# A change to a kernel

A Trainium2 kernel in raw Bass. Each change is traced through the code before it is run; then its result is given, and at the end why.

## The inputs

From the reference program:

~~~python
D_MODEL = 2048
BATCH = 1
SEQ = 512
DEPTH = 1
GRID_W = 64
CTX_LEN = 256
EPS = 1e-6
A_HEADS = 8
A_DK = 128
A_DV = 128
A_W = A_HEADS * A_DV
A_CONV = 5
A_CHUNK = 64
B_HEADS = 8
B_KV = 2
B_HD = 128
B_W = B_HEADS * B_HD
Q_BLOCK = 128
ROPE_THETA = 10000.0
CONV_CH = 2 * A_HEADS * A_DK + A_W
IN_COLS = 2 * A_HEADS * A_DK + 2 * A_W + 4 * A_HEADS + 2 * B_W + 2 * B_KV * B_HD + 2 * D_MODEL
kernel_name = 'hybrid_gdn_gqa_dit_block'
_drawn_inputs = setup_inputs
def setup_inputs(seed: int = 0) -> dict:
    key = jax.random.key(seed)
    ks = jax.random.split(key, 18)
    f32 = jnp.float32
    nrm = lambda k, shape, s: jax.random.normal(k, shape, f32) * s
    dt = jnp.exp(jax.random.uniform(ks[9], (DEPTH, 2, A_HEADS), f32,
                                    minval=float(np.log(1e-3)), maxval=float(np.log(1e-1))))
    return {
        'x': nrm(ks[0], (BATCH, SEQ, D_MODEL), 1.0),
        'c': nrm(ks[1], (BATCH, D_MODEL), 1.0),
        'ctx': nrm(ks[2], (BATCH, CTX_LEN, D_MODEL), 1.0),
        'c_ctx': nrm(ks[3], (D_MODEL,), 1.0),
        'w_mod': nrm(ks[4], (DEPTH, D_MODEL, 3 * D_MODEL), 0.5 * D_MODEL ** -0.5),
        'b_mod': nrm(ks[5], (DEPTH, 3 * D_MODEL), 0.01),
        'norm_w': 1.0 + nrm(ks[6], (DEPTH, D_MODEL), 0.02),
        'w_in': nrm(ks[7], (DEPTH, D_MODEL, IN_COLS), D_MODEL ** -0.5),
        'conv_w': nrm(ks[8], (DEPTH, A_CONV, CONV_CH), A_CONV ** -0.5),
        'a_log': jnp.log(jax.random.uniform(ks[10], (DEPTH, 2, A_HEADS), f32, minval=1.0, maxval=16.0)),
        'dt_bias': dt + jnp.log(-jnp.expm1(-dt)),
        'a_norm_w': 1.0 + nrm(ks[11], (DEPTH, A_DV), 0.02),
        'q_norm_w': 1.0 + nrm(ks[12], (DEPTH, B_HD), 0.02),
        'k_norm_w': 1.0 + nrm(ks[13], (DEPTH, B_HD), 0.02),
        'w_proj_a': nrm(ks[14], (DEPTH, A_W, D_MODEL), A_W ** -0.5),
        'w_proj_b': nrm(ks[15], (DEPTH, B_W, D_MODEL), B_W ** -0.5),
        'w_out': nrm(ks[16], (DEPTH, D_MODEL, D_MODEL), D_MODEL ** -0.5),
    }
def setup_inputs(seed=0):
    import zlib
    import numpy as np
    out = dict(_drawn_inputs(seed))
    spreads = {}
    factors = {'ctx': 5.595,
     'c_ctx': 4.62,
     'b_mod': 8.0,
     'norm_w': 8.0,
     'a_log': 2.847,
     'a_norm_w': 8.0,
     'q_norm_w': 8.0,
     'k_norm_w': 8.0}
    for name, (base, spread) in spreads.items():
        noise = np.random.default_rng([zlib.crc32(name.encode()), seed]).standard_normal(out[name].shape)
        drawn = base * np.exp(spread * noise) if base else spread * noise
        out[name] = __import__('jax').numpy.asarray(drawn.astype(out[name].dtype))
    for name, factor in factors.items():
        out[name] = (out[name] * factor).astype(out[name].dtype)
    return out
~~~

## The kernel

This version passes the check below. Parts that the changes do not touch are left out, as marked.

~~~python
from contextlib import ExitStack
import numpy as np
import concourse.bass as bass
from concourse import mybir
P = 128
DM = 2048
SEQ = 512
CTX = 256
TOK = SEQ + CTX
HEADS = 8
CONV = 5
KV = 2
HD = 128
KT = DM // P
LT = SEQ // P
CT = CTX // P
NT = LT + CT
# ... lines 18 to 23 left out
IDENT, LE, GE, GT, LT_, ONES, EYE32, NEG32 = 0, 128, 256, 384, 512, 640, 768, 800
SEL = NEG32 + 64
NCONST = SEL + 8
def shape_constants():
# ... lines 28 to 35 left out
    consts = np.concatenate(parts, axis=1).astype(np.float32)
    assert consts.shape == (P, NCONST)
    tok = np.arange(SEQ)
    inv = ROPE_THETA ** (-np.arange(HD // 4) / (HD // 4))
# ... lines 40 to 46 stand in the diff
        own.append([dict(g=len(groups), kind=kind, k0=k0, nk=per_piece, col=col, width=width)
                    for k0 in range(0, more.get("kt", KT), per_piece)])
        groups.append(dict(kind=kind, col=col, width=width, **more))
    for j in range(4):
        group("mod", 512 * j, 512, 2, j=j, scale=0)
        group("mod", DM + 512 * j, 512, 2, j=j, scale=1)
# ... lines 53 to 62 left out
    for m in range(16):
        group("pa", 128 * m, 128, 8, m=m, kt=8)
    for j in range(8):
        group("merge", 256 * j, 256, 4, j=j, kt=8)
# ... lines 67 to 69 left out
    for i, p in enumerate(p for g in own[:8] for p in g):
        pieces.append(p)
        if i in EARLY:
            group_of, quarter = EARLY[i]
            pieces.append(own[8 + group_of][quarter])
    pieces += [own[9][2], own[8][3], own[9][3]]
    pieces += [p for g in own[10:] for p in g]
    for gi, g in enumerate(groups):
        at = [n for n, p in enumerate(pieces) if p["g"] == gi]
        g["first"], g["last"] = at[0], at[-1]
        g["late"] = {9: 2, 10: 1}.get(gi, 0)
    assert len(pieces) == sum(len(g) for g in own)
    return groups, pieces
def scan_plan():
    at, end = {}, 0
    def slot(at_kk, **what):
        at.setdefault(at_kk, []).append(what)
    items = []
    for tile in (LT, LT + 1, 0, 3, 1, 2):
        for half in range(2):
# ... lines 90 to 96 stand in the diff
    pairs, n_slots = [], 0
    fwd = [LT, LT + 1] + list(range(LT))
    bwd = [LT + 1, LT] + list(range(LT))[::-1]
    for step in range(NT):
        for half in range(2):
            lat, last = step >= CT, step == NT - 1
            kinds = ["couple5", "ks", "correct5"] + (["qs"] if lat else [None])
            kinds += ["couple6", None, "correct6", None, "z", None]
            kinds += ["az"] * lat + ([None] if last else ["kz"])
            pr = dict(tiles=(fwd[step], bwd[step]), half=half, lat=lat, last=last, at=end, first=n_slots)
# ... lines 107 to 109 left out
            for m, k in enumerate(kinds):
# ... lines 111 to 118 left out
def build(nc, x, c, ctx, c_ctx, w_mod, b_mod, norm_w, w_in, conv_w, a_log, dt_bias, a_norm_w, q_norm_w,
# ... lines 120 to 122 left out
    GROUPS, PIECES = projection_plan()
    UNITS, PAIRS, AT_KK, KK_END, N_SLOTS = scan_plan()
    N_UNITS, N_LAT = len(UNITS), sum(u["lat"] for u in UNITS)
    NP = len(PIECES)
    CONVS = [g for g in GROUPS if g["kind"] == "conv"]
    ITEMS = [dict(what=g["what"], head=2 * g["pair"] + j, g=gi, j=j) for gi, g in enumerate(CONVS) for j in (0, 1)]
    G_CONV0 = [g["kind"] for g in GROUPS].index("conv")
    G_AB = G_CONV0 + len(CONVS)
    MODS = [g for g in GROUPS if g["kind"] == "mod"]
    PAS = [gi for gi, g in enumerate(GROUPS) if g["kind"] == "pa"]
    G_BKV = G_AB + 1
    GATES = [gi for gi, g in enumerate(GROUPS) if g["kind"] == "gate"]
    BQS = [gi for gi, g in enumerate(GROUPS) if g["kind"] == "bq"]
    OUTS = [gi for gi, g in enumerate(GROUPS) if g["kind"] == "out"]
# ... lines 137 to 139 left out
    N_MERGE0 = GROUPS[PAS[-1]]["last"] + 1
    N_OUT0 = GROUPS[OUTS[0]]["first"]
    N_FIN = N_GATE0 + 1 + -(-KK_END // 4)
    assert N_FIN + 15 <= N_BQ0, N_FIN - N_BQ0
    whole = [p["kind"] in ("mod", "ab") for p in PIECES]
    parts_made = np.cumsum([not w for w in whole]).tolist()
    SPLIT = [n for n in range(NP) if not whole[n]]
    mods_made = np.cumsum([p["kind"] == "mod" for p in PIECES]).tolist()
    MOD_AT = [n for n in range(NP) if PIECES[n]["kind"] == "mod"]
    EARLY_AT = [MOD_AT[m] + 1 for m in EARLY]
    BEFORE_LAST = {MOD_AT[m - 6 + 2 * kk]: (MOD_AT[m] + 1, kk) for m in EARLY for kk in range(3)}
    SPLIT_AT = [n - 1 for n in range(NP)]
    for m in EARLY:
        SPLIT_AT[MOD_AT[m] + 1] = MOD_AT[m - 8]
    SPLIT_AT[MOD_AT[63] + 2] = MOD_AT[59]
    LOADS = []
    for n in range(NP):
        if n not in EARLY_AT and n != MOD_AT[63] + 2:
            LOADS.append(n)
        LOADS += [MOD_AT[m] + 1 for m in EARLY if n == MOD_AT[m - 8]]
        LOADS += [MOD_AT[63] + 2] * (n == MOD_AT[61])
    assert sorted(LOADS) == list(range(NP))
    RING_AT = [n for n in range(NP) if PIECES[n]["kind"] != "mod"]
# ... lines 163 to 169 stand in the diff
    H_PARTS_AT = [a + 1 for a in H_AT[:-1]] + [H_AT[-1]]
    def slots_at(n, q):
        return AT_KK.get(4 * (n - N_GATE0 - 1) + q, []) if N_GATE0 < n < N_BQ0 else []
    base = 16512
    A_CONST, A_SMALL, A_RING = 0, 6688, 11104
    A_MASKS = 4 * NCONST
    A_X64 = A_MASKS + 1024
    assert A_X64 + 1024 <= A_SMALL
    A_H = A_RING + 24576
    A_C = A_H + 65536
    A_G = A_C + 32768
    A_T = A_G + 65536
    def at(name, shape, off, dt=f32):
        return nc.alloc_sbuf_tensor_at(name, shape, dt, offset=base + off)
    consts = at("consts", [P, NCONST], A_CONST)
# ... lines 185 to 195 left out
    stat = small("stat", [P, 16])
# ... lines 197 to 203 left out
    DEC = small("decays", [P, NT * 2, 3, 8])
# ... lines 205 to 217 left out
    h_hi = at("h_hi", [P, KT, SEQ], A_H, f32r)
    h_lo = at("h_lo", [P, KT, SEQ], A_H + 32768, f32r)
    A_MODS = [A_H + 24576, A_H + 28672, A_H + 57344, A_H + 61440, A_C + 12288, A_C + 28672]
    raw_mod = [at(f"w_raw_mod{i}", [P, 1024], a) for i, a in enumerate(A_MODS)]
    RING_MOD = len(raw_mod)
# ... lines 223 to 229 stand in the diff
    modv = at("mod_vec", [P, 2, KT, 2], A_T + 9216)
    mrow = at("mod_rows", [P, 512], A_T + 9728)
    G_Q, G_K, G_V, G_O = A_G, A_G + 16384, A_G + 32768, A_G + 49152
    qT = at("qT", [P, HEADS, SEQ], G_Q)
# ... lines 234 to 243 left out
    LL = at("L", [P, 2, 4, P], A_C)
# ... lines 245 to 248 left out
    DD = [at(f"decay{d}", [P, 4, P], A_C + 20480 + 2048 * d) for d in (0, 1)]
    DIAG = at("L_diagonal", [P, 2, 4, 32], A_C + 24576)
    UPPER = at("L_upper", [P, 4, 32], A_C + 25600)
    YY, RR, ZZ = ([at(f"{n}{d}", [P, 4, P], A_C + 12288 + 4096 * o + 2048 * d) for d in (0, 1)]
                  for o, n in enumerate(("invT", "resid", "zval")))
    XC = [at(f"inv32{d}", [P, 4, 32], A_C + 24576 + 512 * d) for d in (0, 1)]
    YC = [at(f"inv32T{d}", [P, 4, 32], A_C + 25600 + 512 * d) for d in (0, 1)]
# ... lines 256 to 302 left out
    with ExitStack() as stack:
        PS = stack.enter_context(nc.psum_tensor("psum", [P, 8 * 512], f32))
        sems = {}
        def S(name):
            if name not in sems:
                sems[name] = stack.enter_context(nc.semaphore(name))
            return sems[name]
        def bank(b, n=512, off=0):
            return PS[:, b * 512 + off:b * 512 + off + n]
        def bank4(b, w=128):
            return PS[:, b * 512:b * 512 + 4 * w].rearrange("p (u n) -> p u n", u=4)
        def other32(b):
            return PS[:, b * 512 + 128:b * 512 + 256].rearrange("p (u n) -> p u n", u=4)
        ident = consts[:, IDENT:IDENT + P]
# ... lines 317 to 324 left out
        HALF_BLOCKS = [[(64 * b + 32 * d, 64 * b + 32 * (1 - d)) for b in (0, 1)] for d in (0, 1)]
# ... lines 326 to 384 left out
        def _(sp):
            def load_unit(p):
                pr = PAIRS[p]
                for d in (0, 1):
                    sp.wait_ge(S("block_out"), 16 * (pr["items"][d] // 4 + 1))
                    if p:
                        sp.wait_ge(S(f"gp{d}"), PAIRS[p - 1]["correct5"] + 1)
                        sp.wait_ge(S("diag"), 2 * p)
                    dst = (XC, YC)[d][d]
                    sp.dma_start(dst[:], block_out[pr["items"][d], 4 * d:4 * d + 4].rearrange("u p j -> p u j")).then_inc(
                        S("inv_in"), 16)
            def load_L(p):
                pr = PAIRS[p]
                for d in (0, 1):
                    if p:
                        sp.wait_ge(S(f"gp{d}"), PAIRS[p - 1]["couple6"] + 1)
                    sp.dma_start(LL[:, d].rearrange("p u n -> p (u n)"), l_scr[pr["items"][d], :, d, :]).then_inc(
                        S("l_in"), 16)
            def load_k_rows(p):
                pr = PAIRS[p]
                for d in (0, 1):
                    if p:
                        sp.wait_ge(S(f"gp{d}"), PAIRS[p - 1]["kz"] + 1)
                    sp.dma_start(KR[:, d].rearrange("p u n -> p (u n)"), kr_scr[pr["items"][d], :, d, :]).then_inc(
                        S("k_rows_in"), 16)
            def load_scores(p):
                pr = PAIRS[p]
                for d in (0, 1):
                    if PAIRS[p - 1]["lat"]:
                        sp.wait_ge(S(f"gp{d}"), PAIRS[p - 1]["az"] + 1)
                    li = UNITS[pr["items"][d]]["li"]
                    sp.dma_start(AT[:, d].rearrange("p u n -> p (u n)"), at_scr[li, :, d, :]).then_inc(
                        S("scores_in"), 16)
            def scan_transfers(kk):
                for u in UNITS:
                    i = u["i"]
                    if kk == u["at"] + 2:
                        sp.wait_ge(S("k_rows"), i + 1)
                        sp.dma_start(kr_scr[i], KR[:].rearrange("p d u n -> p d (u n)")).then_inc(S("k_rows_out"), 16)
                    if kk == u["at"] + 4:
# ... lines 425 to 431 stand in the diff
                    if u["lat"] and kk == u["at"] + 10:
                        for d in (0, 1):
                            sp.wait_ge(S("scoresT"), 2 * u["li"] + d + 1)
                        sp.dma_start(at_scr[u["li"]], AT[:].rearrange("p d u n -> p d (u n)")).then_inc(
                            S("scores_out"), 16)
                if kk == PAIRS[0]["at"] - 6:
                    sp.wait_ge(S("block_in"), 16 * N_UNITS)
                    sp.wait_ge(S("diagonal"), N_UNITS)
                    load_unit(0)
                    sp.wait_ge(S("l_out"), 16 * N_UNITS)
                    load_L(0)
                    sp.wait_ge(S("k_rows_out"), 16 * N_UNITS)
                    load_k_rows(0)
                    sp.wait_ge(S("scores_out"), 16 * N_LAT)
                for p, pr in enumerate(PAIRS[:-1]):
                    after = PAIRS[p + 1]
                    if kk == pr["at_correct5"] + 1:
                        load_unit(p + 1)
                    if kk == pr["at_couple6"] + 1:
                        load_L(p + 1)
                    if after["lat"] and kk == pr["at_z"] + 2:
                        load_scores(p + 1)
# ... lines 454 to 463 stand in the diff
                    m = mods_made[n] - 1
                    before = MOD_AT[m - RING_MOD] if m >= RING_MOD else None
                else:
                    r = n - mods_made[n]
                    before = RING_AT[r - 2] if r >= 2 else None
                if before is not None:
                    if whole[before]:
                        sp.wait_ge(S("w_used"), before + 1)
                    else:
                        sp.wait_ge(S("w_hi"), parts_made[before])
                        sp.wait_ge(S("w_lo"), parts_made[before])
                place, loaded, _ = raw_of(n)
                sp.dma_start(part3(place, p), src_of(p)).then_inc(loaded, 16)
                for q in range(4):
                    scan_transfers(4 * (n - 3 - N_GATE0 - 1) + q)
            for t in range(LT):
                sp.wait_ge(S("out_ready"), 12 + t + 1)
                sp.dma_start(out[0, t * P:(t + 1) * P, 1536:2048], ost[t][:]).then_inc(S(f"out_last{t}"), 16)
            for i in range(4):
                sp.wait_ge(S(f"out_dma{i}"), 16 * 3)
# ... lines 484 to 494 stand in the diff
            for i in range(2):
                pool.memset(rawc[i][:], 0.0).then_inc(S("zeroed"), 1)
            pool.wait_ge(S("prep"), 1)
            pool.wait_ge(S("w_used"), N_GATE0)
            def decay_rhs(u):
                for d in (0, 1):
                    col = unit_col(d, u["tile"], 4 * u["half"])
                    m = (GT, LT_)[d]
                    mask = consts[:, m:m + P].unsqueeze(1).to_broadcast([P, 4, P])
                    if u["i"]:
                        pool.wait_ge(S("decay_mm"), 2 * u["i"])
                    for part_t, g_t in ((GMH, g_hi), (GML, g_lo)):
                        ins = pool.tensor_tensor(part_t[d][:], mask,
                                                 g_t[:, col:col + 4].bitcast(f32).unsqueeze(2).to_broadcast([P, 4, P]), ALU.mult)
                    ins.then_inc(S("decay_rhs"), 1)
            def mask_scores(u):
                for d in (0, 1):
                    m = (GE, LE)[d]
                    pool.wait_ge(S("decayed"), 2 * u["li"] + d + 1)
                    pool.tensor_tensor(DD[d][:], DD[d][:], consts[:, m:m + P].unsqueeze(1).to_broadcast([P, 4, P]),
# ... lines 515 to 524 left out
            def block_steps(k0, k1):
                for k in range(k0, k1):
                    outer = OUTER[:, 0:(31 - k) * k].rearrange("p (r j) -> p r j", j=k)
                    below = BL[:, k + 1:32, 0:k]
                    pool.tensor_tensor(outer, BL[:, k + 1:32, k:k + 1].to_broadcast([P, 31 - k, k]),
                                       BL[:, k:k + 1, 0:k].to_broadcast([P, 31 - k, k]), ALU.mult).then_inc(S("block_steps"), 1)
# ... lines 531 to 594 left out
            for j in range(4):
                pool.wait_ge(S("zeroed"), 6 + j + 1)
                pool.dma_start(gsum[j][0:1, :], b_mod[0:1, 2 * DM + 512 * j:2 * DM + 512 * j + 512]).then_inc(S("gsum_bias"), 16)
# ... lines 598 to 640 left out
        def _(act):
            link = [0]
            def ln(ins):
                link[0] += 1
                ins.then_inc(S("act_chain"), 1)
                act.wait_ge(S("act_chain"), link[0])
# ... lines 647 to 652 left out
                if i >= 2:
                    act.wait_ge(S("w_used"), SPLIT[i - 2] + 1)
                act.activation(part(whi[i % 2], p), part(place, p), ACT.Copy).then_inc(S("w_hi"), 1)
            def x_square(t):
# ... lines 657 to 663 stand in the diff
            def x_columns(t):
                for q4 in range(4):
                    n = 4 * t + q4
                    act.wait_ge(S("xt_ready"), n + 1)
                    act.activation(xnT[:, 4 * q4:4 * q4 + 4, t * P:(t + 1) * P], bank4(n % 4), ACT.Copy).then_inc(
                        S("xt_evac"), 1)
# ... lines 670 to 674 left out
            def conv_raw(ci):
                it = ITEMS[ci]
                g = CONVS[it["g"]]
                act.wait_ge(S("w_used"), g["last"] + 1)
# ... lines 679 to 683 left out
                lat = act.activation(rawc[ci % 2][:, 2:2 + SEQ], bank(b0 + it["j"]), ACT.Copy)
                if it["what"] == "q":
                    lat.then_inc(S("conv_raw"), 1)
# ... lines 687 to 689 left out
            def conv_silu(ci):
# ... lines 691 to 697 left out
                dst = qT if it["what"] == "q" else kTl
                ln(act.activation(dst[:, h, :], a[:, 0:SEQ], ACT.Silu))
# ... lines 700 to 702 left out
                act.activation(a[:, 0:SEQ], dst[:, h, :], ACT.Square).then_inc(S("item_ready"), 1)
            def prepare(slot):
# ... lines 705 to 716 left out
                elif k == "decay":
                    for d in (0, 1):
                        act.wait_ge(S("decay_mm"), 2 * i + d + 1)
                        if i:
                            act.wait_ge(S("L"), 2 * i)
                        if u["li"]:
                            act.wait_ge(S("scoresT_mm"), 2 * u["li"])
                        act.activation(DD[d][:], bank4(4 + 2 * d), ACT.Exp).then_inc(S("decay"), 1)
                elif k == "at":
                    for d in (0, 1):
# ... lines 727 to 729 left out
                        act.activation(AT[:, d], bank4(4 + 2 * d), ACT.Copy).then_inc(S("scoresT"), 1)
# ... lines 731 to 744 left out
            def scan(slot):
# ... lines 746 to 748 left out
                for d in (0, 1):
                    ps = bank4(4 + 2 * d + slot["i"] % 2)
# ... lines 751 to 757 left out
                    elif k == "z":
                        act.wait_ge(S(f"gp{d}"), slot["i"] + 1)
                        act.activation(ZZ[d][:], ps, ACT.Copy).then_inc(done, 1)
            def bq_rows(j):
                act.wait_ge(S("w_used"), GROUPS[BQS[j]]["last"] + 1)
# ... lines 763 to 767 left out
            def square(i, src):
                act.activation(sqj[:], src, ACT.Square, accum_out=ssq_a[:, i:i + 1]).then_inc(S("qk_ssq"), 1)
# ... lines 770 to 773 left out
                act.wait_ge(S("bq_evac"), 4 * (j + 1))
                for t in tiles:
                    for h in range(4):
                        square(16 * j + 4 * t + h, bqr[:, t, (4 * j + h) * P:(4 * j + h + 1) * P])
# ... lines 778 to 783 stand in the diff
            for n in range(N_PA0):
                for m in range(NP):
# ... lines 786 to 797 stand in the diff
                        if gi:
                            act.wait_ge(S("mod_cols_mm"), gi)
                        act.activation(mrow[:], bank(6 + gi % 2), ACT.Copy).then_inc(S("mod_rows"), 1)
                for j in range(4):
# ... lines 802 to 807 left out
                if 0 <= r < LT:
                    for h in range(HEADS):
# ... lines 810 to 812 left out
                        act.activation(sqj[:], o_acc[:, r, h * P:(h + 1) * P], ACT.Square,
                                       accum_out=ssq_o[:, k:k + 1]).then_inc(S("o_ssq"), 1)
# ... lines 815 to 827 left out
                if n == GROUPS[BQS[0]]["last"] + 1:
                    bq_rows(0)
                if n == GROUPS[BQS[0]]["last"] + 2:
                    q_squares(0, *range(LT))
                    qk_std(2, 0, 16)
                for gi, g in enumerate(CONVS):
                    e = n - g["last"] - g["late"]
# ... lines 835 to 839 left out
                if n == GROUPS[G_BKV]["first"] + 4:
                    act.wait_ge(S("w_used"), GROUPS[G_AB]["last"] + 1)
# ... lines 842 to 861 left out
                if n == N_GATE0:
                    g = GROUPS[G_BKV]
                    for t in range(NT):
                        if t == 0:
                            act.wait_ge(S("w_used"), g["last"] + 1)
# ... lines 867 to 904 left out
            def att_exp(i):
# ... lines 906 to 908 left out
                act.activation(probs[i % 2][:], PS[:, (i % 2) * 1024:(i % 2) * 1024 + TOK], ACT.Exp,
                               bias=nmax[:, i:i + 1], scale=HD ** -0.5, accum_out=rsum[:, i:i + 1]).then_inc(
# ... lines 911 to 945 left out
        def _(dve):
            link = [0]
            def ln(ins):
                link[0] += 1
                ins.then_inc(S("dve_chain"), 1)
                dve.wait_ge(S("dve_chain"), link[0])
# ... lines 952 to 961 left out
            for d, m in enumerate((LE, GE)):
                dve.tensor_copy(tri_r[d][:], consts[:, m:m + P]).then_inc(S("triangles"), 1)
            dve.wait_ge(S("rowsT"), 1)
            dve.tensor_copy(cols[:], bank(0, 97)).then_inc(S("cols"), 1)
            def x_var(t):
                dve.wait_ge(S("x_ssq"), t + 1)
                dve.tensor_scalar(stat[:, t:t + 1], stat[:, t:t + 1], 1.0 / DM, EPS, ALU.mult, ALU.add).then_inc(
                    S("x_var"), 1)
# ... lines 970 to 976 stand in the diff
                k0 = 4 * g["j"]
                dve.wait_ge(S("mod_cols_mm"), gi + 1)
                src = bank(6 + gi % 2, 8).rearrange("p (k v) -> p k v", v=2)
                off = 48 + 16 * g["scale"] + k0
                b = cols[:, off:off + 4].unsqueeze(2).to_broadcast([P, 4, 2])
                dst = modv[:, g["scale"], k0:k0 + 4, :]
                if not g["scale"]:
                    dve.tensor_tensor(dst, src, b, ALU.add).then_inc(S("mod_evac"), 1)
                    return
                dve.tensor_tensor(dst, src, b, ALU.add).then_inc(S("mod_evac"), 1)
                dve.wait_ge(S("mod_evac"), gi + 1)
                ln(dve.scalar_tensor_tensor(out=dst, in0=dst, scalar=1.0,
                                            in1=cols[:, 32 + k0:36 + k0].unsqueeze(2).to_broadcast([P, 4, 2]),
                                            op0=ALU.add, op1=ALU.mult))
            def h_columns(j):
                dve.wait_ge(S("xt_evac"), 4 * NT)
                for k in range(4 * j, 4 * j + 4):
                    for v, (a0, a1) in enumerate(((0, SEQ), (SEQ, TOK))):
# ... lines 995 to 1021 left out
                            ins.then_inc(S("conv_done"), 1)
            def v_rows(ci):
                h = ITEMS[ci]["head"]
                dve.wait_ge(S("item_pe"), ci + 1)
# ... lines 1026 to 1045 stand in the diff
                if k == "gram":
                    dve.wait_ge(S("gram_mm"), i + 1)
                    for d in (0, 1):
# ... lines 1049 to 1068 stand in the diff
                    src, dst = ((XC, YC), (YC, XC))[d]
                    dve.transpose(dst[d][:].rearrange("p u n -> p (u n)"), src[d][:].rearrange("p u n -> p (u n)")).then_inc(
                        S("inv32"), 1)
            def scan(slot):
# ... lines 1073 to 1077 left out
                for d in (0, 1):
                    tile = pr["tiles"][d]
                    b = 4 + 2 * d + slot["i"] % 2
                    ps = bank4(b)
# ... lines 1082 to 1085 left out
                    if k == "couple6":
                        r0 = 64 * d
                        dve.tensor_copy(PM[r0:r0 + 64], bank4(b, 64)[r0:r0 + 64]).then_inc(done, 1)
                    elif k == "couple5":
                        for c0, _ in HALF_BLOCKS[d]:
                            ins = dve.tensor_copy(PM[c0:c0 + 32, :, 0:32], bank4(b, 32)[c0:c0 + 32])
                        ins.then_inc(done, 1)
                    elif k == "correct6":
                        r0, c0 = 64 * d, 64 * (1 - d)
                        dve.tensor_scalar(YY[d][r0:r0 + 64, :, c0:c0 + 64], bank4(b, 64)[r0:r0 + 64], -1.0, None,
                                          ALU.mult).then_inc(S(f"gy{d}"), 1)
                    elif k == "correct5":
                        if p == 0:
                            dve.wait_ge(S("zeroed"), 6)
                        for c0, r0 in HALF_BLOCKS[d]:
                            dve.tensor_scalar(YY[d][c0:c0 + 32, :, r0:r0 + 32], bank4(b, 32)[c0:c0 + 32], -1.0, None, ALU.mult)
                        c0, r0 = HALF_BLOCKS[d][d]
                        dve.tensor_scalar(X64[r0:r0 + 32, :, c0 % 64:c0 % 64 + 32], other32(b)[r0:r0 + 32], -1.0, None,
                                          ALU.mult).then_inc(done, 1)
                    elif k == "ks":
# ... lines 1106 to 1111 left out
                    elif k == "qs":
                        first = p < 2 * CT + 4
                        for u in range(4):
                            h = 4 * half + u
                            o, decay = o_acc[:, tile, h * P:(h + 1) * P], DEC[:, tile * 2 + d, 0, h:h + 1]
# ... lines 1117 to 1134 left out
            def out_rows(j):
                if j < 3:
                    dve.wait_ge(S("w_used"), GROUPS[OUTS[j]]["last"] + 1)
# ... lines 1138 to 1206 left out
            def modg_sums(q):
# ... lines 1208 to 1211 left out
                for kk in range(2):
                    k = MODG[q]["k0"] + kk
                    if kk or q >= 4:
                        dve.wait_ge(S("modg_used"), 2 * q + 1 if kk else 2 * q - 6)
# ... lines 1216 to 1390 left out
        def _(pe):
            pe.wait_ge(S("const_in"), 16)
            pe.wait_ge(S("rows_in"), 80)
            pe.transpose(bank(0, 97), rows[:], ident[0:97, 0:97]).then_inc(S("rowsT"), 1)
            def x_transposes(t):
                pe.wait_ge(S("xn"), t + 1)
                for q4 in range(4):
                    n = 4 * t + q4
                    if n >= 4:
# ... lines 1400 to 1406 stand in the diff
                for q in range(4):
                    ins = pe.matmul(bank(b, 2, 2 * q), rows_t[:, q * P:(q + 1) * P], consts[:, SEL:SEL + 2], start=True, stop=True)
                ins.then_inc(S(f"{name}_cols_mm"), 1)
            def item_work(ci):
# ... lines 1411 to 1413 left out
                if it["what"] == "v":
                    if ci > 8:
                        pe.wait_ge(S("v_evac"), ci - 8)
                    for t in range(LT):
                        pe.transpose(bank4(6)[:, t, :], a[:, t * P:(t + 1) * P], ident)
                    for t in range(CT):
                        ins = pe.transpose(bank(7, P, 128 + t * P), a[:, 516 + t * P:516 + (t + 1) * P], ident)
# ... lines 1421 to 1429 left out
            def three(out_ap, lhs, rhs, first, last, shared=False):
# ... lines 1431 to 1433 left out
                return pe.matmul(out_ap, ll, rh, start=False, stop=last, skip_group_check=shared)
            def prepare(slot):
# ... lines 1436 to 1438 left out
                if k == "kt":
# ... lines 1440 to 1447 left out
                elif k == "decay":
                    for d in (0, 1):
                        pe.wait_ge(S("decay_rhs"), 2 * i + d + 1)
                        if i:
                            pe.wait_ge(S("decay"), 2 * i)
# ... lines 1453 to 1455 left out
                        pe.matmul(bank4(4 + 2 * d), tri_r[d][:], GML[d][:], start=False, stop=True).then_inc(S("decay_mm"), 1)
                elif k == "gram":
                    if i:
                        for d in (0, 1):
                            pe.wait_ge(S("L"), 2 * i)
                    for w, h in enumerate(heads):
                        kt = kT_of(h, tile)
# ... lines 1463 to 1475 left out
            def scan(slot):
# ... lines 1477 to 1482 left out
                for d in (0, 1):
# ... lines 1484 to 1488 left out
                    else:
                        pe.wait_ge(S("scoresT"), 2 * N_LAT)
                        pe.wait_ge(S("L"), 2 * N_UNITS)
# ... lines 1492 to 1501 left out
                    for u in range(4):
                        h = 4 * half + u
                        if k == "couple6":
                            r0, c0 = 64 * (1 - d), 64 * d
# ... lines 1506 to 1515 left out
                        elif k == "correct5":
# ... lines 1517 to 1519 left out
                            c0, r0 = HALF_BLOCKS[d][d]
# ... lines 1521 to 1533 left out
            def piece(n, halves=(0, 1), ks=None):
# ... lines 1535 to 1537 left out
                first, last = n == g["first"], n == g["last"]
# ... lines 1539 to 1588 left out
                for kk in ks or range(p["nk"]):
# ... lines 1590 to 1595 left out
                    if kind in ("conv", "gate", "merge"):
                        src = (h_hi, h_lo)
# ... lines 1598 to 1600 left out
                        if kind == "merge":
                            src = (b_hi, b_lo)
# ... lines 1603 to 1605 left out
                        for j in (0, 1):
                            w = (wh[:, kk, j * P:(j + 1) * P], wl[:, kk, j * P:(j + 1) * P])
                            ins = three(bank(b0 + j), w, (src[0][:, k, :], src[1][:, k, :]), st, sp_)
                        if kind == "conv" and g["what"] != "q":
                            for j in (0, 1):
                                w = (wh[:, kk, j * P:(j + 1) * P], wl[:, kk, j * P:(j + 1) * P])
                                ins = three(bank(b0 + 2, 256, 256 * j), w, (hc_hi[:, k, :], hc_lo[:, k, :]),
                                            st and j == 0, sp_, shared=True)
                        if kind == "gate":
                            if kk == p["nk"] - 1:
                                ins.then_inc(S("w_used"), 1)
                            if n == N_GATE0 + 1 and kk == 0:
# ... lines 1618 to 1620 left out
                            for s in slots_at(n, kk):
# ... lines 1622 to 1625 left out
                    elif kind in ("bkv", "bq", "out"):
                        b0 = {"out": 4 * (g.get("j", 0) % 2), "bq": 4 * g.get("half", 0)}.get(kind, 0)
                        for t in range(NT if kind == "bkv" else LT):
# ... lines 1629 to 1633 left out
                            elif t < LT:
                                l = (h_hi[:, k, t * P:(t + 1) * P], h_lo[:, k, t * P:(t + 1) * P])
                            else:
                                l = (hc_hi[:, k, (t - LT) * P:(t - LT + 1) * P], hc_lo[:, k, (t - LT) * P:(t - LT + 1) * P])
                            ins = three(bank(b0 + t), l, (wh[:, kk, :], wl[:, kk, :]), st, sp_)
                if kind != "gate" and kk == p["nk"] - 1:
                    ins.then_inc(S("w_used"), 1)
            pe.wait_ge(S("silu_c"), 1)
            for n in range(N_PA0):
                piece(n, ks=(3,) if n in EARLY_AT else None)
                if n in BEFORE_LAST:
                    early, kk = BEFORE_LAST[n]
                    piece(early, ks=(kk,))
                for t in range(NT):
                    if n == X_AT[t] + 4:
                        x_transposes(t)
                if n == X_AT[1]:
                    pe.wait_ge(S("conv_rows_in"), 16)
                    pe.transpose(bank(5, 120), crows[:], ident[0:120, 0:120]).then_inc(S("rowsT"), 1)
                for gi in range(len(MODS)):
                    if n == COLS_AT[gi]:
                        mod_cols(mrow, 6 + gi % 2, "mod", gi + 1)
                r = n - N_FIN
                if 6 <= r < 10:
                    if r == 6:
                        pe.wait_ge(S("y_ready"), LT)
                    for h in (2 * (r - 6), 2 * (r - 6) + 1):
                        if h >= 4:
                            pe.wait_ge(S("a_tmp"), h - 3)
                        for t in range(LT):
                            ins = pe.transpose(bank4(4 + h % 4)[:, t, :], o_acc[:, t, h * P:(h + 1) * P], ident)
                        ins.then_inc(S("yt_ready"), 1)
                for gi, g in enumerate(CONVS):
                    e = n - g["last"] - g["late"]
                    if e in (3, 4):
                        item_work(2 * gi + e - 3)
                if n == GROUPS[G_BKV]["first"] + 4:
                    pe.wait_ge(S("ab_cols"), 1)
                    for t in range(NT):
                        ins = pe.matmul(bank(6, 32, 32 * t), ab_c[:, t * P:(t + 1) * P], consts[:, EYE32:EYE32 + 32],
                                        start=True, stop=True)
                    ins.then_inc(S("ab_rows"), 1)
                if n == GROUPS[G_BKV]["first"] + 6:
# ... lines 1677 to 1679 left out
                    for d in (0, 1):
                        for w, m in enumerate(((LE, GT, ONES), (GE, LT_, ONES))[d]):
                            ins = pe.matmul(sums[:, :, d, w, :], consts[:, m:m + P], logs[:, :, d, :], start=True, stop=True)
# ... lines 1683 to 1765 left out
~~~

## The check

Each version is built for the chip and then run in the instruction-level simulator with its race detector on. The run must end, and the outputs must be finite and agree with the reference within bounds. A version can fail by a data race, a semaphore race, a deadlock, NaN or inf, wrong values, a read of memory that it has not written, or a refusal by the build. The simulator fills memory that was never written with NaN and refuses most reads of bytes that still belong to an earlier tile.

## Change 1, to the kernel above

~~~diff
--- before.py
+++ after.py
@@ -40,7 +40,7 @@
     ang = np.concatenate([(tok // GRID_W)[:, None] * inv, (tok % GRID_W)[:, None] * inv], axis=-1)
     rope = np.concatenate([np.cos(ang), np.sin(ang)], axis=1).astype(np.float32)
     return consts, rope
-EARLY = {31: (0, 0), 39: (1, 0), 47: (0, 1), 55: (1, 1), 63: (0, 2)}
+EARLY = {27: (0, 0), 35: (1, 0), 43: (0, 1), 51: (1, 1), 59: (0, 2)}
 def projection_plan():
     groups, own = [], []
     def group(kind, col, width, per_piece, **more):
@@ -90,7 +90,7 @@
             lat, i = tile < LT, len(items)
             it = dict(tile=tile, half=half, lat=lat, i=i, li=sum(o["lat"] for o in items), at=end)
             items.append(it)
-            for m, k in ((0, "kt"), (1, "decay"), (2, "gram"), (3, "qk"), (9, "at"))[:5 if lat else 3]:
+            for m, k in ((0, "kt"), (1, "decay"), (2, "gram"), (5, "lower"), (7, "upper"), (3, "qk"), (9, "at"))[:7 if lat else 5]:
                 slot(end + m, kind=k, item=i)
             end += 11 if lat else 8
     end += 6
@@ -163,7 +163,7 @@
     MODG = [dict(k0=2 * (q // 4), nk=2, col=2 * DM + 512 * (q % 4), width=512, kind="mod") for q in range(32)]
     MODG_AT = [N_FIN + r for r in (1, 2, 3, 4, *range(7, 35))]
     assert MODG_AT[-1] < GROUPS[BQS[0]]["last"]
-    X_AT = [1 + 3 * t for t in range(NT)]
+    X_AT = [1 + 2 * t for t in range(NT)]
     COLS_AT = [g["last"] + 2 for g in MODS[:-1]] + [MODS[-1]["last"] + 1]
     MODV_AT = [n + 1 for n in COLS_AT[:-1]] + [COLS_AT[-1]]
     H_AT = [max(MODV_AT[gi], X_AT[-1] + 6) for gi, g in enumerate(MODS) if g["scale"]]
@@ -223,7 +223,8 @@
     hc_hi = at("hc_hi", [P, KT, CTX], A_C, f32r)
     hc_lo = at("hc_lo", [P, KT, CTX], A_C + 16384, f32r)
     xnT = at("xnT", [P, KT, TOK], A_G)
-    xt = [at(f"x_rows{i}", [P, DM], A_G + 49152 + 8192 * i) for i in range(2)]
+    A_X = [A_G + 49152, A_G + 57344, A_H + 8192, A_H + 16384, A_H + 40960, A_H + 49152]
+    xt = [at(f"x_rows{t}", [P, DM], a) for t, a in enumerate(A_X)]
     junk = at("junk", [P, DM], A_T)
     rows = at("rows", [97, P], A_T + 8192)
     crows = at("conv_rows", [120, P], A_T + 8704)
@@ -425,7 +426,7 @@
                         for d in (0, 1):
                             sp.wait_ge(S("L"), 2 * i + d + 1)
                         sp.dma_start(l_scr[i], LL[:].rearrange("p d u n -> p d (u n)")).then_inc(S("l_out"), 16)
-                    if kk == u["at"] + 6:
+                    if kk == u["at"] + 8:
                         sp.wait_ge(S("diagonal"), i + 1)
                         sp.dma_start(block_in[i].rearrange("e p j -> p e j"),
                                      DIAG[:].rearrange("p d u j -> p (d u) j")).then_inc(S("block_in"), 16)
@@ -454,10 +455,6 @@
                     if not after["last"] and kk == pr["at_z"] + 3:
                         load_k_rows(p + 1)
             sp.dma_start(consts[:], consts_in).then_inc(S("const_in"), 16)
-            for r0, n, src in ((0, 16, c[0, :]), (16, 16, c_ctx), (32, 16, norm_w[0, :]), (48, 48, b_mod[0, :]),
-                               (96, 1, a_norm_w[0, :])):
-                sp.dma_start(rows[r0:r0 + n, :], src.rearrange("(t p) -> t p", p=P)).then_inc(S("rows_in"), 16)
-            sp.dma_start(crows[:], conv_w[0].rearrange("t (c p) -> (t c) p", p=P)).then_inc(S("conv_rows_in"), 16)
             for n in LOADS:
                 p = PIECES[n]
                 if p["kind"] == "mod":
@@ -484,11 +481,12 @@
                 sp.wait_ge(S(f"out_last{i}"), 16)
         @block.gpsimd
         def _(pool):
+            pool.wait_ge(S("rows_in"), 80)
             for t in range(NT):
                 if t >= 2:
-                    pool.wait_ge(S("xt_ready"), 4 * (t - 1))
+                    pool.wait_ge(S(f"x_in{t % 2}"), 16 * (t // 2))
                 src = x[0, t * P:(t + 1) * P, :] if t < LT else ctx[0, (t - LT) * P:(t - LT + 1) * P, :]
-                pool.dma_start(xt[t % 2][:], src).then_inc(S(f"x_in{t % 2}"), 16)
+                pool.dma_start(xt[t][:], src).then_inc(S(f"x_in{t % 2}"), 16)
             pool.dma_start(alog[:], a_log[0].rearrange("d h -> (d h)").partition_broadcast(P)).then_inc(S("alog_in"), 16)
             pool.dma_start(dtb[:], dt_bias[0].rearrange("d h -> (d h)").partition_broadcast(P)).then_inc(S("alog_in"), 16)
             pool.wait_ge(S("h_lo"), 2 * KT)
@@ -657,7 +655,7 @@
                 act.wait_ge(S(f"x_in{t % 2}"), 16 * (t // 2 + 1))
                 if t > 0:
                     act.wait_ge(S("x_ssq"), t)
-                act.activation(junk[:], xt[t % 2][:], ACT.Square, accum_out=stat[:, t:t + 1]).then_inc(S("x_ssq"), 1)
+                act.activation(junk[:], xt[t][:], ACT.Square, accum_out=stat[:, t:t + 1]).then_inc(S("x_ssq"), 1)
             def x_std(t):
                 act.wait_ge(S("x_var"), t + 1)
                 act.activation(stat[:, 8 + t:9 + t], stat[:, t:t + 1], ACT.Sqrt).then_inc(S("x_std"), 1)
@@ -778,6 +776,10 @@
             def qk_std(step, a0, a1):
                 act.wait_ge(S("qk_var"), step)
                 act.activation(ssq_a[:, a0:a1], ssq_a[:, a0:a1], ACT.Sqrt).then_inc(S("qk_std"), 1)
+            for r0, n, src in ((0, 16, c[0, :]), (16, 16, c_ctx), (32, 16, norm_w[0, :]), (48, 48, b_mod[0, :]),
+                               (96, 1, a_norm_w[0, :])):
+                act.dma_start(rows[r0:r0 + n, :], src.rearrange("(t p) -> t p", p=P)).then_inc(S("rows_in"), 16)
+            act.dma_start(crows[:], conv_w[0].rearrange("t (c p) -> (t c) p", p=P)).then_inc(S("conv_rows_in"), 16)
             act.wait_ge(S("cols"), 1)
             act.activation(sc2[:].rearrange("p k v -> p v k"), cols[:, 0:32].rearrange("p (v k) -> p v k", v=2),
                            ACT.Silu).then_inc(S("silu_c"), 1)
@@ -786,12 +788,12 @@
                     if SPLIT_AT[m] == n:
                         hi_part(m)
                 for t in range(NT):
+                    if n == X_AT[t] + 4:
+                        x_columns(t)
+                    if n == X_AT[t] + 1:
+                        x_std(t)
                     if n == X_AT[t]:
                         x_square(t)
-                    if n == X_AT[t] + 1:
-                        x_std(t)
-                    if n == X_AT[t] + 4:
-                        x_columns(t)
                 for gi, g in enumerate(MODS):
                     if n == g["last"] + 1:
                         act.wait_ge(S("w_used"), n)
@@ -970,7 +972,7 @@
             def x_norm(t):
                 dve.wait_ge(S("x_std"), t + 1)
                 ln(dve.reciprocal(stat[:, 8 + t:9 + t], stat[:, 8 + t:9 + t]))
-                dve.tensor_scalar(xt[t % 2][:], xt[t % 2][:], stat[:, 8 + t:9 + t], None, ALU.mult).then_inc(
+                dve.tensor_scalar(xt[t][:], xt[t][:], stat[:, 8 + t:9 + t], None, ALU.mult).then_inc(
                     S("xn"), 1)
             def mod_columns(gi):
                 g = MODS[gi]
@@ -1026,20 +1028,19 @@
                 dve.tensor_copy(vl[:, :, h * P:(h + 1) * P], bank4(6))
                 dve.tensor_copy(vc[:, :, h * P:(h + 1) * P], bank(7, 256, 128).rearrange("p (t n) -> p t n", t=CT)).then_inc(
                     S("v_evac"), 1)
-            def negated_blocks(i):
-                if i:
+            def negated_blocks(i, d):
+                if i and not d:
                     dve.wait_ge(S("block_in"), 16 * i)
-                for d in (1, 0):
-                    dve.wait_ge(S("L"), 2 * i + d + 1)
-                    for q in range(4):
-                        own = slice(32 * q, 32 * q + 32)
-                        neg = consts[own, NEG32 + 32 * d:NEG32 + 32 * d + 32].unsqueeze(1).to_broadcast([32, 4, 32])
-                        dst = UPPER[own] if d else DIAG[own, 0]
-                        ins = dve.tensor_tensor(dst, LL[own, d, :, own], neg, ALU.mult)
-                    if d:
-                        ln(ins)
-                dve.transpose(DIAG[:, 1].rearrange("p u n -> p (u n)"), UPPER[:].rearrange("p u n -> p (u n)")).then_inc(
-                    S("diagonal"), 1)
+                dve.wait_ge(S("L"), 2 * i + d + 1)
+                for q in range(4):
+                    own = slice(32 * q, 32 * q + 32)
+                    neg = consts[own, NEG32 + 32 * d:NEG32 + 32 * d + 32].unsqueeze(1).to_broadcast([32, 4, 32])
+                    dst = UPPER[own] if d else DIAG[own, 0]
+                    ins = dve.tensor_tensor(dst, LL[own, d, :, own], neg, ALU.mult)
+                if d:
+                    ln(ins)
+                    dve.transpose(DIAG[:, 1].rearrange("p u n -> p (u n)"), UPPER[:].rearrange("p u n -> p (u n)")).then_inc(
+                        S("diagonal"), 1)
             def prepare(slot):
                 k, u = slot["kind"], UNITS[slot["item"]]
                 i, tile, half = u["i"], u["tile"], u["half"]
@@ -1049,20 +1050,20 @@
                         dve.wait_ge(S("decay"), 2 * i + d + 1)
                         if i:
                             dve.wait_ge(S("l_out"), 16 * i)
+                            dve.wait_ge(S("diagonal"), i)
                         for w in range(4):
                             col = unit_col(d, tile, 4 * half + w)
                             ins = dve.scalar_tensor_tensor(out=LL[:, d, w, :], in0=bank4(5)[:, w, :],
                                                            scalar=crow[:, col:col + 1], in1=DD[d][:, w, :],
                                                            op0=ALU.mult, op1=ALU.mult)
                         ins.then_inc(S("L"), 1)
-                    if not u["lat"]:
-                        negated_blocks(i)
+                elif k in ("upper", "lower"):
+                    negated_blocks(i, k == "upper")
                 elif k == "qk":
                     dve.wait_ge(S("qk_mm"), u["li"] + 1)
                     for d in (0, 1):
                         dve.wait_ge(S("L"), 2 * i + d + 1)
                         dve.tensor_tensor(DD[d][:], bank4(7), DD[d][:], ALU.mult).then_inc(S("decayed"), 1)
-                    negated_blocks(i)
             def inverse_blocks(p):
                 for d in (0, 1):
                     dve.wait_ge(S("inv_in"), 32 * (p + 1))
@@ -1400,7 +1401,7 @@
                         pe.wait_ge(S("xt_evac"), n - 3)
                     for u in range(4):
                         k = 4 * q4 + u
-                        ins = pe.transpose(bank4(n % 4)[:, u, :], xt[t % 2][:, k * P:(k + 1) * P], ident)
+                        ins = pe.transpose(bank4(n % 4)[:, u, :], xt[t][:, k * P:(k + 1) * P], ident)
                     ins.then_inc(S("xt_ready"), 1)
             def mod_cols(rows_t, b, name, count):
                 pe.wait_ge(S(f"{name}_rows"), count)
~~~

### Trace

1. Hunks in order.
- `EARLY` keys move from 31, 39, 47, 55, 63 to 27, 35, 43, 51, 59. This alters piece order, `MOD_AT`, `EARLY_AT`, `BEFORE_LAST`, `SPLIT_AT`, `LOADS` and `RING_AT`.
- The scan plan gains "lower" at +5 and "upper" at +7, and slot kinds go to `[:7 if lat else 5]`.
- `X_AT` stride goes from 3 to 2.
- `xt` goes from 2 tiles to 6, four of them inside `A_H`.
- The `block_in` store moves from at+6 to at+8.
- `rows` and `crows` DMAs move from SP to ACT; Pool waits `rows_in` 80 first.
- Pool x loads wait on `x_in` instead of `xt_ready`.
- `x_square`, `x_norm` and `x_transposes` index `xt[t]`; the ACT x tests are reordered.
- `negated_blocks` is split by direction, and gram waits `diagonal`.

2. The x tiles. Relative to `A_H`, tiles 2 to 5 cover 8192–16384, 16384–24576, 40960–49152 and 49152–57344. `raw_mod` covers 24576–32768 and 57344–65536 there, so they abut without overlap. These bytes also belong to `h_hi` and `h_lo` (k 4 to 11). Do the writes of `h_hi` and `h_lo` overwrite an x tile too soon? `h_columns` begins with `dve.wait_ge(S("xt_evac"), 4 * NT)`, so all 24 evacuations, and hence all transposes reading the tiles, are complete. That closes the reuse.

3. x loads. Each tile is loaded once, so losing the `xt_ready` wait drops no needed reuse guard. The `x_in` semaphores are shared by t parity: t=2 waits `x_in0` ≥ 16, t=4 waits 32, and t=3 and t=5 do the same on `x_in1`. One DMA per semaphore is in flight, so counts cannot mix.

4. `rows` on ACT. ACT issues them before its `cols` wait; PE waits `rows_in` 80 and Pool does too. All five must land for 80. ACT does not wait for them before issuing, so no cycle appears.

5. X timing. `X_AT` = 1, 3, 5, 7, 9, 11. Squares occur at those n, std one later, columns and transposes at 5, 7, …, 15. On ACT at n=5, columns(0) precedes square(2) under either test order, since t ascends. PE transposes(2) at n=9 need xn 3, whose std is at ACT n=6. The last evacuation is at n=15, before `H_AT[0]` = max(18, 17) = 18. DVE loop placement is left out.

6. Scan blocks. "lower" reads `LL[:,0]` into `DIAG[:,0]`. "upper" fills `UPPER`, chains, and transposes into `DIAG[:,1]`, incrementing `diagonal`. The next "lower" waits `block_in` 16·i; the store now follows at+8 and waits `diagonal` i+1. For a context item of length 8, the store at at+8 precedes the next lower at +13. `LL` overwrite by the next gram waits both `l_out` and `diagonal` i, so that read is protected.

7. Piece order with the new keys. There are 64 mod pieces. `MOD_AT[27]`=27 with early piece 28; `MOD_AT[35]`=36, early 37; `MOD_AT[43]`=45, early 46; `MOD_AT[51]`=54, early 55; `MOD_AT[59]`=63, early 64; `MOD_AT[63]`=68. No early piece follows 68 now, so `pieces += [own[9][2], own[8][3], own[9][3]]` lands at 69, 70, 71. Previously 69 was the fifth early piece and 70 was own[9][2].

8. h supply for early pieces. `H_AT` = 18, 35, 53, 69. Quarter 0 first runs at n=21, quarter 1 at `MOD_AT[37]`=39, quarter 2 at `MOD_AT[53]`=57. Each comes after its h columns.

9. Splitting order. `SPLIT` begins 28, 37, 46, 55, 64, 69, 70, 71. Defaults are `SPLIT_AT[n] = n - 1`, so `SPLIT_AT[69]`=68. The unchanged line `SPLIT_AT[MOD_AT[63] + 2] = MOD_AT[59]` gives `SPLIT_AT[70]`=63. ACT's loop `if SPLIT_AT[m] == n: hi_part(m)` therefore makes part 70 at n=63 and part 69 at n=68. Before the change, the parts were at `MOD_AT[55]`, `MOD_AT[59]` and n−1, in piece order. Does anything count on piece order?

10. The counts do. `parts_made` is a cumulative sum over piece index: `parts_made[64]`=5, `[69]`=6, `[70]`=7. Each hi part adds 1 to `w_hi`. After parts for 64, `w_hi`=5; `hi_part(70)` brings 6 while piece 69 is not split. A threshold of 6, meant to mean "69 is split", is met by 70.

11. Could this stall instead? `LOADS` near the end is …, 66, 70, 67, 68, 69, 71, …. Load 70 has r=6, before=`RING_AT[4]`=64, and needs `w_hi` and `w_lo` ≥ 5. `hi_part(70)` needs `w_used` ≥ 65, met by piece 64, whose hi part is made at n=54. Load 69 (r=5) waits on piece 55, threshold 4. If the low part of 70 waits `w_hi` ≥ 7, it stands until ACT reaches n=68; the printed ACT work from 64 to 68 needs nothing from that. No cycle is visible.

12. The consumer in print is SP's load 71: r=7, `before = RING_AT[5]` = 69. It waits `w_hi` ≥ `parts_made[69]` = 6 and `w_lo` ≥ 6, then overwrites the raw slot of piece 69, which the two-back rule shows it shares. With `w_lo` produced in the same `SPLIT_AT` order, 6 is reached by the low part of 70, and the low part of 69 may still be reading that slot. Nothing orders the DMA behind it.

13. PE piece 69 meets the same fault. Its wait lines and the low-part code are left out, but the counts available are these. It uses split buffer i%2 = 1 (i=5), while part 70 filled buffer 0. At count 6 buffer 1's low half, possibly its high half also, still holds piece 55's split or is being written. Stale weights would give finite wrong values, yet the access is unordered first.

14. Ranking. The x tiles, the transfers and the scan blocks close. The inversion of parts 69 and 70 is fixed by the plan, not by timing, and leaves both the raw-slot reload and the weight read unordered with the split of 69. The race detector should report this before any value comparison. A hang or wrong values remain lesser possibilities through the omitted lines.

Verdict before the run: it fails with a data race (chance of passing: 7 in 100).

### Result

The version failed with a data race.

~~~text
RaceCondition: Single-core race (core 0)
WRITE(w_raw1_71) without proper synchronization with prior op READ(w_raw1_71) which is DVE instruction #89, but this WRITE is only synchronized with DVE instructions through #88. The current op is SDMA packets on HWDGE queue of SP (qSPDynamicHW) engines 0,1,2,3,4,5,6,7,8,9,10,11,12,13,14,15 (#72 on engine 0).
Prior Instruction I-4606 : DVE TensorTensor wait:S[w_hi]>=6 out=[dt.float32r@w_lo1_75_set:[[1024, 128], [1, 1024]]] in=[dt.float32@w_raw1_71_set:[[1024, 128], [1, 1024]], dt.float32@w_hi1_73_set:[[1024, 128], [1, 1024]]] op=AluOpType.subtract  update:S[w_lo]++1
Current Instruction I-346 :  SP DMACopy wait:S[w_lo]>=6 out=[dt.float32@w_raw1_71_set:[[1024, 128], [256, 4], [1, 256]]] in=[dt.float32@w_in_dram_set+16565504:[[10784, 128], [1380352, 4], [1, 256]]] queue=qSPDynamicHW mode=Copy oob_is_err=True cce_op=AluOpType.bypass single_packet=False ant_dge_precooked=True  update:S[w_in1]+=16
~~~

## Trying a fix

Steps 9 and 12 found this: the SP write waits `w_lo` >= 6, while DVE #89, after `w_hi` >= 6, still reads `w_raw1` for piece 69. `own[9][2]` stays at 69, but `MOD_AT[63]` went from 67 to 68, so all three `+ 2` lines must name `+ 1`.

~~~diff
--- before.py
+++ after.py
@@ -152,11 +152,11 @@
     for m in EARLY:
         SPLIT_AT[MOD_AT[m] + 1] = MOD_AT[m - 8]
-    SPLIT_AT[MOD_AT[63] + 2] = MOD_AT[59]
+    SPLIT_AT[MOD_AT[63] + 1] = MOD_AT[59]
     LOADS = []
     for n in range(NP):
-        if n not in EARLY_AT and n != MOD_AT[63] + 2:
+        if n not in EARLY_AT and n != MOD_AT[63] + 1:
             LOADS.append(n)
         LOADS += [MOD_AT[m] + 1 for m in EARLY if n == MOD_AT[m - 8]]
-        LOADS += [MOD_AT[63] + 2] * (n == MOD_AT[61])
+        LOADS += [MOD_AT[63] + 1] * (n == MOD_AT[61])
     assert sorted(LOADS) == list(range(NP))
     RING_AT = [n for n in range(NP) if PIECES[n]["kind"] != "mod"]
~~~

Splits now run 64, 69, 70, 71 at 55-or-earlier, 63, 69 and 70, and loads end 66, 69, 67, 68, 70, 71, so every count again means its own piece. Load 69 needs only counts of 4; the split at 63 waits for it, and load 66 before it needs `w_used` of 60, so no cycle shows. Left-out lines may hide a second fault in the x tiles or scan blocks. Chance of passing: 85 in 100.

The patched version passed the check.

The pass agrees with the split order 69, 70, 71 that the patched lines give; the patched version was not run on a chip. The patch cures the fault, keeps every hunk, and adds no wait. "all three `+ 2` lines must name `+ 1`" is too strong: with split order mended, load 71's count is right wherever 69 loads; the two `LOADS` lines keep the early load, and no run tested them alone. The forecast's missing cycle rests partly on left-out waits.

## Why change 1 failed

A cumulative count of at least N proves that a given part finished only if N increments cannot come without that part's own. `parts_made` counts in piece order, while ACT splits in the order of `SPLIT_AT`. Before the change `MOD_AT[63] + 2` was the first piece after the early ones, so both orders agreed and the two-back wait protected the raw slot.

A chip can be harmed: no wait in the failing code holds the DMA behind that read, so low weights can come from piece 71's data (not run).

The trace in hindsight. The forecast was right, and steps 9, 10 and 12 decided it.

Step 7 is false in "Previously 69 was the fifth early piece and 70 was own[9][2]": recounted, they were 68 and 69. Nothing later used those two numbers.

Step 12 assumed that the low parts follow `SPLIT_AT`; the message bears this out. Step 13 rested on left-out wait lines, and its early weight read on PE stays unconfirmed; the patched version splits 69 before 70, so that inversion is absent there. The result shows a race where step 11 weighed a stall.

To carry over. When a change moves keys in a piece schedule, recompute every fixed offset such as `MOD_AT[63] + 2`, and check that no cumulative semaphore threshold can be reached without the part it stands for; a split order that matches the counted order is enough.
